# A change to a kernel

A Trainium2 kernel in raw Bass. Each change is traced through the code before it is run; then its result is given, and at the end why.

## The inputs

From the reference program:

~~~python
D_MODEL = 1024
BATCH = 1
SEQ = 512
DEPTH = 1
N_HEADS_A = 8
HEAD_DIM_A = 64
ROT_DIM = HEAD_DIM_A // 4
ROPE_THETA = 500000.0
N_HEADS_IDX = 8
HEAD_DIM_IDX = 64
TOPK_MAX = 256
Q_BLOCK = 128
N_HEADS_R = 4
HEAD_DIM_RK = 128
HEAD_DIM_RV = 256
RET_CHUNK = 128
RET_THETA = 10000.0
D_FF = 2816
NORM_EPS = 1e-6
NEG = -1e30
SPLIT_SIZES = (
    N_HEADS_A * HEAD_DIM_A,
    N_HEADS_A * HEAD_DIM_A,
    N_HEADS_A * HEAD_DIM_A,
    N_HEADS_IDX * HEAD_DIM_IDX,
    HEAD_DIM_IDX,
    N_HEADS_IDX,
    N_HEADS_R * HEAD_DIM_RK,
    N_HEADS_R * HEAD_DIM_RK,
    N_HEADS_R * HEAD_DIM_RV,
    N_HEADS_R * HEAD_DIM_RV,
    D_MODEL,
    D_MODEL,
)
D_IN = sum(SPLIT_SIZES)
D_MIX = D_MODEL
NSA_HEADS = 8
NSA_KV_GROUPS = 2
NSA_HEAD_DIM = 64
NSA_HPG = NSA_HEADS // NSA_KV_GROUPS
CMP_BLOCK = 32
CMP_STRIDE = 16
CMP_HIDDEN = 256
SLC_BLOCK = 64
SLC_TOPK = 8
WINDOW = 512
FORCE_SCORE = 1e4
GLA_HEADS = 4
GLA_DK = 64
GLA_DV = 128
GLA_GATE_RANK = 16
GLA_TAU = 16.0
def setup_inputs(seed=0):
    out = dict(first_inputs(seed))
    for name, value in second_inputs(seed + 1).items():
        if name != "x":
            out[name + "_2"] = value
    return out
def setup_inputs(seed=0):
    import zlib
    import numpy as np
    out = dict(_drawn_inputs(seed))
    spreads = {}
    factors = {'b_ada': 4.107,
     'norm1_w': 7.286,
     'gn_w': 8.0,
     'norm2_w': 7.428,
     'nsa_q_norm_2': 8.0,
     'nsa_k_norm_2': 8.0,
     'cmp_pos_k_2': 8.0,
     'cmp_pos_v_2': 2.724,
     'gla_b_gate_2': 2.895,
     'conv_b_2': 4.06,
     'gla_out_norm_2': 2.957}
    for name, (base, spread) in spreads.items():
        noise = np.random.default_rng([zlib.crc32(name.encode()), seed]).standard_normal(out[name].shape)
        drawn = base * np.exp(spread * noise) if base else spread * noise
        out[name] = __import__('jax').numpy.asarray(drawn.astype(out[name].dtype))
    for name, factor in factors.items():
        out[name] = (out[name] * factor).astype(out[name].dtype)
    return out
~~~

## The kernel

This version passes the check below. Parts that the changes do not touch are left out, as marked.

~~~python
import numpy as np
import concourse.bass as bass
from concourse import mybir
from contextlib import ExitStack
S, D, P, T = 512, 1024, 128, 4
FF = 2816
NEG = -1e30
GONE = -3e38
def const_columns():
    f = np.float32
    p = np.arange(P)
    tri = np.where(p[None, :] <= p[:, None], 0.0, NEG)
# ... lines 13 to 19 left out
    after = (same & (p[:, None] > p[None, :])).astype(f)
# ... lines 21 to 49 left out
def weight_plan():
    plan = []
    def block(key, w, rows, cols, kt=2, first=0, among=None, start=0):
        for j, k in enumerate(range(first, first + rows, kt)):
            plan.append((key, j, w, k, min(kt, first + rows - k), cols))
            if among and j >= start:
                plan.append(among.pop(0))
    def ada(groups, kt):
        return [(f"ada{g}", k, "w_ada", k, kt, [(g * 1024, 1024)]) for g in groups for k in range(0, 8, kt)]
    def w_in(names, among=None):
        at = {"ik": 2048, "iq": 1536, "qa": 0, "ka": 512, "va": 1024, "qr": 2120, "kr": 2632, "vr0": 3144, "vr1": 3656,
              "gr0": 4168, "gr1": 4680, "ga0": 5192, "ga1": 5704, "gb0": 6216, "gb1": 6728}
        for n in names.split():
            block(n, "w_in", 8, [(at[n], 72 if n == "ik" else 512)], 8 if n == "ik" else 2, among=among)
    plan += [("ada01", k, ("w_ada", "w_ada"), 0, 8, [(P * k, P), (D + P * k, P)]) for k in range(8)]
    w_in("ik iq qr kr vr0 vr1 qa ka va gr0 gr1")
    w_in("ga0 ga1 gb0 gb1", ada((2, 3), 1))
    for n in (0, 1):
        block(f"ap{n}", "w_attn_proj", 4, [(512 * n, 512)])
    among = ada((4,), 1)
    for n in (0, 1):
        block(f"rp{n}", "w_ret_proj", 8, [(512 * n, 512)], among=among, start=1 - n)
    for n in (0, 1):
        block(f"wo{n}", "w_out", 8, [(512 * n, 512)], among=among)
    among = ada((5,), 1)
    for j in range(11):
        for c in range(4):
            plan.append((f"up{j}", c, ("w_ffn_gate", "w_ffn_up"), 2 * c, 2, [(256 * j, 256), (256 * j, 256)]))
            if j > 1 and among:
                plan.append(among.pop(0))
# ... lines 80 to 90 left out
    for j in range(11):
        block(f"2up{j}", ("w_up_2", "w_up_2"), 8, [(256 * j, 256), (FF + 256 * j, 256)])
# ... lines 93 to 96 left out
NR, NH, NP = 4, 4, 8
SEVEN = ("dn", "2dn")
GROUPS = [("7", 0), ("7", 1), ("1", 0), ("1", 1), ("7", 2), ("1", 2)] + [(z, u) for z in "25634" for u in range(3)]
# ... lines 100 to 123 stand in the diff
    def mark(self, *events):
        self.n += 1
        for ev in events:
            assert self.known or ev not in self.at, ev
            assert not self.known or self.at[ev] == self.n, ev
            self.at[ev] = self.n
        return self.sem, 1
    def of(self, event):
        return self.sem, (self.at[event] if self.known else 1)
    def now(self):
        return self.sem, self.n
    def settle(self):
        self.n, self.known = 0, True
class On:
    def __init__(self, eng):
        self.eng, self.seen = eng, {}
    def wait_ge(self, sem, value):
        if value > self.seen.get(sem.name, 0):
            self.seen[sem.name] = value
            self.eng.wait_ge(sem, value)
# ... lines 144 to 149 left out
class Weave:
    def __init__(self, ticks, begin):
        self.ticks, self.begin, self.k, self.due, self.sides = ticks, begin, 0, [], []
    def steps(self, name):
        while self.k < len(self.ticks) and self.ticks[self.k][0] == name:
            self.begin(self.k)
            yield self.ticks[self.k][1]
            self.k += 1
            self.run(self.k)
            for entry in list(self.sides):
                if self.k % entry[1] == 0 and next(entry[0], "end") == "end":
                    self.sides.remove(entry)
    def run(self, upto):
        while ready := [x for x in self.due if x[0] <= upto]:
            self.due.remove(ready[0])
            ready[0][1]()
    def after(self, n, f):
        self.due.append((self.k + n, f))
    def beside(self, side, every=1):
        self.sides.append([side, every])
    def settle(self):
        self.run(1 << 30)
    def finish(self):
        self.settle()
        for entry in list(self.sides):
            for _ in entry[0]:
                self.settle()
            self.sides.remove(entry)
        self.settle()
def schedule(chunks):
    place = {(c[0], c[1]): i for i, c in enumerate(chunks)}
    ticks = []
# ... lines 182 to 190 left out
    def up(prefix):
# ... lines 192 to 199 left out
    for key in "qr kr vr0 vr1 qa ka va".split():
# ... lines 201 to 206 left out
    tile("ga0", ["ga0"], 4, 2)
    for key in "ga1 gb0".split():
        tok(key, 4)
    tile("gb1", ["gb1"], 4, 2)
# ... lines 211 to 213 left out
    for key in ("rp1", "wo0", "wo1"):
# ... lines 215 to 227 left out
    sums = {i for i, c in enumerate(chunks) if c[0].startswith("ada")}
    ring = place["2ck", 0]
    plain = [i for i in range(ring) if i not in sums]
    rank = {i: n for n, i in enumerate(plain)}
    avail, at, slot, before = [(v, None) for v in range(NH)], NP, {}, {}
    hi_at, done, load_at = ([[] for _ in range(len(ticks) + 2)] for _ in range(3))
    lows, used, load = [], set(range(NP)), NP + NR
    for k, (name, what, i, last) in enumerate(ticks):
        if k and name == "up" and ticks[k - 1][0] == "wo1":
            avail += [(v, place["wo1", 1]) for v in (NH, NH + 1)]
        if k and name == "2wg" and ticks[k - 1][0] == "2wn":
            avail += [(v, place["2wn1", 1]) for v in (NH, NH + 1)]
        here = max(n for n, p in enumerate(plain) if p <= i)
# ... lines 241 to 243 left out
        while at < ring and at - NR in used:
            if at in sums:
                done[k].append(at)
                used.add(at)
            elif at in rank:
                while avail and avail[0][0] >= NH and not (place["up0", 0] <= at < place["2kv", 0] or at >= place["2up0", 0]):
                    avail.pop(0)
# ... lines 251 to 255 left out
                slot[at], before[at] = avail.pop(0)
                hi_at[k].append(at)
                if at > i:
                    lows.append(at)
                else:
                    done[k].append(at)
                    used.add(at)
            at += 1
        assert i not in rank or i in slot, (name, what)
        if last and i in rank:
            avail.append((slot[i], i))
        while load < ring and load - NR in used:
            load_at[k].append(load)
            load += 1
    assert at == ring
    return place, ticks, hi_at, done, load_at, slot, before
def program(nc, x_in, cst_in, prm_in, bc_in, brow_in, wst, down_in, out):
    f32, f32r = mybir.dt.float32, mybir.dt.float32r
    ALU, ACT, AX = mybir.AluOpType, mybir.ActivationFunctionType, mybir.AxisListType
    MUL, ADD, SUB, MAX, MIN = ALU.mult, ALU.add, ALU.subtract, ALU.max, ALU.min
    CO, NCST = offsets([(k, v.shape[1]) for k, v in const_columns().items()])
# ... lines 277 to 283 stand in the diff
        offs.append(offs[-1] + P * n * (c[2] is not None))
    ctx = ExitStack()
    with ctx:
        def sb(name, shape, dt=f32):
            return ctx.enter_context(nc.sbuf_tensor(name, shape, dt))
        def sem(name):
            return ctx.enter_context(nc.semaphore(name))
# ... lines 291 to 300 left out
        X = sb("X", [P, T, D])
# ... lines 302 to 305 left out
        CST = sb("CST", [P, NCST])
# ... lines 307 to 310 left out
        ST = sb("ST", [P, 640])
# ... lines 312 to 314 left out
        sums_dram = nc.dram_tensor("sums_dram", (len(SEVEN), 4, 11, P, 512), f32, kind="Internal").ap()
        bank = [ctx.enter_context(nc.psum_tensor(f"bank{i}", [P, 512], f32)) for i in range(8)]
        dense, small = Count(sem("s_dense")), Count(sem("s_small"))
        w_hi, act = Count(sem("s_w_hi")), Count(sem("s_act"))
        w_lo, dve = Count(sem("s_w_lo")), Count(sem("s_dve"))
        pool = Count(sem("s_pool"))
        counts = (dense, small, w_hi, act, w_lo, dve, pool)
        s_raw = [sem(f"s_raw{i}") for i in range(NR)]
# ... lines 323 to 329 stand in the diff
        def C(name, a=0, n=None):
            o, w = CO[name]
            return CST[:, o + a:o + (w if n is None else a + n)]
# ... lines 333 to 343 left out
        def stream(i):
# ... lines 345 to 347 left out
            n = SEVEN.index(key[:-1])
            w = down_in[n].rearrange("(k p) n -> p k n", p=P)
            if key[-1] in SUMMED:
                kept = sums_dram[n, SUMMED.index(key[-1])].rearrange("a p c -> p a c")
# ... lines 352 to 354 left out
        def part_of_raw(i):
            to = raw[:, i % NR, 0:widths[i]]
            return to.rearrange("p (k n) -> p k n", k=2) if chunks[i][2] is None and widths[i] == 1024 else to
# ... lines 358 to 362 left out
        def last_sum(g):
            return dve.of(("sum", max(i for i, c in enumerate(chunks) if c[0] == f"ada{g}")))
# ... lines 365 to 415 left out
        LEAST, SUMS = ST[:, 576:592], ST[:, 592:608]
# ... lines 417 to 421 left out
        SGR = [A(11264 + 512 * i, 512) for i in range(4)]
# ... lines 423 to 436 left out
        TN = [A(7264 + 512 * i, 512) for i in range(4)]
# ... lines 438 to 441 left out
        FULL = {n: CST[:, o0 + 1024 * i:o0 + 1024 * i + 1024].rearrange("p (l g n) -> p l g n", l=16, g=2) for i, n in enumerate("kv")}
        SR = [A(9312 + 256 * i, 256).rearrange("p (j v) -> p j v", j=2) for i in range(4)]
        AT = CST[:, o0 + 1024:o0 + 1536]
        TL = A(1632, 512)
# ... lines 446 to 461 left out
        SUMT = CST[:, o0:o0 + 2048]
        SUMMED = "6547"
        BANKS = {z: b for zs, b in (("74", (4, 5)), ("16", (6, 7)), ("2", (0, 1)), ("53", (2, 3))) for z in zs}
        PART = {"1": 0, "5": 0, "7": 1, "6": 1, "2": 2, "3": 2, "4": 3}
        BLOCK = {"dn": "up", "2dn": "2up"}
# ... lines 467 to 476 stand in the diff
            i = LEFT_IN[n]
            if i > 4:
                return [LEFTS[:, o:o + 1024] for o in (2048 * i - 6144, 2048 * i - 5120)]
            return [EF[:, 0:1024] if i == 0 else h[:, 2 * i - 2:2 * i, :].rearrange("p a s -> p (a s)") for EF, h in ((EHF, Hh), (ELF, Hl))]
        def left(z, p, r):
            a = 256 * (p % 4) + 128 * r
            return [x[:, a:a + 128] for x in split_left(GROUPS.index((z, p // 4)))]
        def left_ready(key, n):
# ... lines 485 to 488 left out
            return dve.of((BLOCK[key], "act", 2 * last + 1) if z in "24" else (key, "left sum", z, u))
        def left_free(key, n):
            if LEFT_IN[n] > 4:
                return dve.of((key, "left", 19))
# ... lines 493 to 501 left out
        class Attention:
            def __init__(self, tag, branches, scr, pt, tbank, vbanks, both):
                self.tag, self.scr, self.pt, self.sbanks, self.tbank, self.vbanks, self.both = tag, scr, pt, [4, 5], tbank, vbanks, both
                self.units = [(i, hps, br) for i, sets in enumerate((((0, 1, 2, 3),), ((0, 1), (2, 3)), ((0,), (1,), (2,), (3,)), ((0,), (1,), (2,), (3,))))
                              for hps in sets for br in branches]
                self.first, self.last = branches[0], branches[-1]
                self.base = [sum(2 * len(hps) for _, hps, _ in self.units[:u]) % 16 for u in range(len(self.units))]
# ... lines 509 to 515 left out
        def tensor_program(e, on):
            w = Weave(ticks, lambda k: None)
# ... lines 518 to 532 left out
            def turn(b, srcs, ready, event):
# ... lines 534 to 537 left out
                x.then_inc(*small.mark(event))
# ... lines 539 to 582 left out
            def column_sum(g, b):
# ... lines 584 to 588 left out
                x.then_inc(*small.mark(("summed", g)))
                free[b] = dve.of(("mod", g))
            def row_sum(g, banks):
# ... lines 592 to 596 left out
                x.then_inc(*small.mark(("summed", g)))
# ... lines 598 to 670 left out
            def index():
                for _ in range(12):
                    yield
                for i in (1, 2, 3):
                    n = (i + 1) * P
                    for hps in {1: ((0, 1, 2, 3),), 2: ((0, 1), (2, 3)), 3: ((0,), (1,), (2, 3))}[i]:
                        on.wait_ge(*act.of(("iq", "T", i)))
                        on.wait_ge(*dve.of(("ik", "T")))
                        for b in {index_bank(i, hp, j)[0] for hp in hps for j in (0, 1)}:
                            claim(b)
                        for hp in hps:
                            for j in (0, 1):
                                r = half(j)
                                b, o = index_bank(i, hp, j)
                                x = mm(bank[b][:, o:o + n], iqT[r, hp, tok(i)], ikT[r, 0:n], True, True)
                                x.then_inc(*small.mark(("index", i, 2 * hp + j)))
                                free[b] = act.of(("relu", i, 2 * hp + j))
                        for _ in hps:
                            yield
                            yield
                            if i > 1:
                                yield
# ... lines 693 to 703 left out
            def retention():
                for t in range(T):
                    for hp in (0, 1):
# ... lines 707 to 712 left out
                        x.then_inc(*small.mark(("inner", t, hp)))
# ... lines 714 to 716 left out
                        on.wait_ge(*dve.of(("inner", t, hp)))
# ... lines 718 to 808 left out
            by_tile("ga0", ["ga0"], 8, WIDE, H1, lambda t, n: act.of(("ga0", t)), lambda t: w.finish() if t == 0 else None, 2, True)
# ... lines 810 to 819 left out
            by_tile("gb1", ["gb1"], 8, WIDE, H1, lambda t, n: act.of(("gb1", t)), flip=True)
# ... lines 821 to 827 left out
            by_tile("rp1", ["rp1"], 8, WIDE, HY, lambda t, n: dve.of(("rp1", t)), flip=True)
# ... lines 829 to 833 left out
            by_tile("wo0", ["wo0"], 8, merged, HM, lambda t, n: dve.of(("wo0", t)))
            by_tile("wo1", ["wo1"], 8, merged, HM, lambda t, n: dve.of(("wo1", t)), lambda t: w.after(TURN[t], lambda: norm_turn("n2", t)))
            def up(prefix, tag, freed, fourth=None):
# ... lines 837 to 860 left out
            def seven(key, freed, each=lambda s: None):
                for s, z, g, rows in w.steps(key):
                    i = place[key + z, g]
                    on.wait_ge(*w_lo.of(i))
                    on.wait_ge(*dve.of((key, "left", GROUPS.index((z, g // 2)))))
# ... lines 866 to 1112 left out
        def scalar_program(e, on):
            early = set()
# ... lines 1115 to 1196 left out
            def index():
                for _ in range(12):
                    yield
                for i in (1, 2, 3):
                    n = (i + 1) * P
                    for h in range(8):
                        m = 8 * (i - 1) + h
                        on.wait_ge(*small.of(("index", i, h | 2 if i == 1 else h)))
                        if m >= 2:
                            on.wait_ge(*dve.of(("score", m - 2)))
                        b, o = index_bank(i, h // 2, h % 2)
                        e.activation(RL[m % 2][:, 0:n], bank[b][:, o:o + n], ACT.Relu, scale=0.125).then_inc(*act.mark(("relu", i, h)))
                        yield
                        if i > 1 and h % 2:
                            yield
# ... lines 1212 to 1318 left out
            for t, _, j in w.steps("ga0"):
                if j == 3:
# ... lines 1321 to 1324 left out
                    on.wait_ge(*dense.of(("ga0", t, 0)))
                    e.activation(sga[:, t, :], bank[t % 2][:, :], ACT.Sigmoid).then_inc(*act.mark(("ga0", t)))
# ... lines 1327 to 1335 left out
            for t, n, j in w.steps("gb1"):
                if j == 3:
                    on.wait_ge(*dense.of(("gb1", t, 0)))
                    e.activation(sgb[:, 4 + t, :], bank[t][:, :], ACT.Sigmoid).then_inc(*act.mark(("gb1", t)))
# ... lines 1340 to 1348 left out
            def merged_high(*ks):
                for k in ks:
                    on.wait_ge(*dve.of(("m", k)))
                    on.wait_ge(*(dense.of(("ap1", T - 1)) if k < 4 else dense.of(("rp1", T - 1, 0))))
                    e.activation((Ah if k < 4 else Hh)[:, k, :], sga[:, k, :], ACT.Copy).then_inc(*act.mark(("m", "high", k)))
            for j, t in w.steps("rp0"):
                if j == 3:
                    w.after(2, lambda t=t: merged_high(t))
            for t, n, j in w.steps("rp1"):
# ... lines 1358 to 1360 left out
            for _ in w.steps("wo0"):
# ... lines 1362 to 1369 left out
            def left_high(key, n, freed=None):
# ... lines 1371 to 1373 left out
                e.activation(hi[:, 0:256 * x.shape[1]].rearrange("p (a q) -> p a q", q=256), x, ACT.Copy).then_inc(*act.mark((key, "left", n)))
            for j, a, c in w.steps("up"):
# ... lines 1376 to 1381 left out
                if c == 3 and (j or a):
                    for m in (0, 1):
                        k = 2 * j + m
                        on.wait_ge(*dense.of(("up", j, m)))
                        if k >= 4:
                            on.wait_ge(*dve.of(("up", "act", k - 4)))
                        e.activation(SGR[k % 4], bank[up_bank(j, m)][:, :], ACT.Silu).then_inc(*act.mark(("up", "gate", k)))
            def after_dn(t):
                def root():
# ... lines 1391 to 1393 left out
                    on.wait_ge(*dve.of(("dn", "left", 20)))
# ... lines 1395 to 1398 left out
            def take(z, event, to, ready):
                for r in (0, 1):
                    on.wait_ge(*dense.of(("dn", z, r)))
                    on.wait_ge(*ready(r))
                    e.activation(to[r], bank[BANKS[z][r]][:, :], ACT.Copy).then_inc(*act.mark(("dn", event, r)))
            for s, z, g, rows in w.steps("dn"):
# ... lines 1405 to 1424 left out
            for t, _, j in w.steps("2kv"):
                if j == 3:
                    on.wait_ge(*dense.of(("2kv", t, 0)))
                    on.wait_ge(*dve.of(("dn", "left", 20)))
# ... lines 1429 to 1548 left out
            for j, a, c in w.steps("2up"):
# ... lines 1550 to 1555 left out
                if c == 3 and (j or a):
                    cw = W("cw").rearrange("p (w c) -> p w c", w=3)
                    for m in (0, 1):
                        for half in (0, 1):
                            ch, y = 22 * half + 2 * j + m, (4 * j + 2 * m + half) % 5
                            n = 4 * j + 2 * m + half
                            on.wait_ge(*dense.of(("2up", j, m + 2 * half)))
                            if n >= 5:
                                on.wait_ge(*dve.of(("2up", "act", (n - 5) // 2)))
                            e.activation(CV[y], bank[up_bank(j, m + 2 * half)][:, :], ACT.Identity, scale=cw[:, 2, ch:ch + 1], bias=W("cb", ch, 1)).then_inc(*act.mark(("2up", "tap", ch)))
                        k = 2 * j + m
                        g = (4 * j + 2 * m) % 5
                        on.wait_ge(*dve.of(("2up", "conv", k)))
                        e.activation(CV[g], CV[g], ACT.Silu).then_inc(*act.mark(("2up", "gate", k)))
# ... lines 1570 to 1572 left out
        def vector_program(e, on):
            early = set()
            def consume(i):
                if i in early:
                    return
                early.add(i)
                key, k, n = chunks[i][0], chunks[i][1], width(i)
                if key.startswith("ada"):
                    g = int(key[3:])
                    on.wait_ge(*landed(i))
                    on.wait_ge(*(row_ready[g] if k == 0 else dve.now()))
                    acc = ACC[:, g % 2, :]
                    e.scalar_tensor_tensor(out=acc, in0=raw[:, i % NR, 0:n], scalar=SC[:, k:k + 1], in1=acc, op0=MUL, op1=ADD).then_inc(*dve.mark(("sum", i)))
# ... lines 1586 to 1601 stand in the diff
                    on.wait_ge(*small.of(("summed", g - 2)))
                e.memset(ACC[:, g % 2, :], 0.0).then_inc(*dve.mark(("open", g)))
                row_ready[g] = (s_row[g % 2], 16 * (g // 2))
            def tt(o, a, b, op, *events):
                return e.tensor_tensor(o, a, b, op).then_inc(*dve.mark(*events))
# ... lines 1607 to 1609 left out
            def stt(o, a, s, b, op0, op1, *events):
                return e.scalar_tensor_tensor(out=o, in0=a, scalar=s, in1=b, op0=op0, op1=op1).then_inc(*dve.mark(*events))
# ... lines 1612 to 1617 left out
            def own():
                on.wait_ge(*dve.now())
# ... lines 1620 to 1636 left out
            def norm_low(tag, t):
                full, _ = norm_full(tag, t)
                for n in (0, 1):
                    hi = Hh[:, 4 * n:4 * n + 4, tok(t)]
                    on.wait_ge(*act.of((tag, "high", t, n)))
                    tt(Hl[:, 4 * n:4 * n + 4, tok(t)], full[:, 512 * n:512 * n + 512].rearrange("p (j q) -> p j q", j=4), hi.bitcast(f32), SUB, *[(tag, "low", t)] * n)
# ... lines 1643 to 1678 left out
            def take_columns(g, to, b):
                on.wait_ge(*small.of(("summed", g)))
# ... lines 1681 to 1683 left out
            def take_rows(g, banks, *ready):
                on.wait_ge(*small.of(("summed", g)))
# ... lines 1686 to 1754 left out
            def index():
                for _ in range(12):
                    yield
                for i in (1, 2, 3):
                    n, acc = (i + 1) * P, MASK[i]
                    for h in range(8):
                        m = 8 * (i - 1) + h
                        on.wait_ge(*act.of(("relu", i, h)))
                        wt = IW[:, i, h:h + 1]
                        if h == 0:
                            ts(acc, RL[m % 2][:, 0:n], wt, None, MUL, None, ("score", m))
                        else:
                            own()
                            stt(acc, RL[m % 2][:, 0:n], wt, acc, MUL, ADD, ("score", m))
                        yield
                        if i > 1 and h % 2:
                            yield
                    own()
                    tt(acc[:, i * P:n], acc[:, i * P:n], C("cm", 384, 128), ADD, ("scored", i))
                    scored.add(i)
# ... lines 1775 to 1815 left out
            def retention():
                on.wait_ge(s_bc, 16)
                for t in range(T):
                    for hp in (0, 1):
                        hs, p, pc = (2 * hp, 2 * hp + 1), 2 * t + hp, slice(256 * hp, 256 * hp + 256)
                        on.wait_ge(*small.of(("inner", t, hp)))
# ... lines 1822 to 1864 left out
            def attention(a, mask, mready, coef, cready):
# ... lines 1866 to 1880 left out
                def scale(u):
# ... lines 1882 to 1884 left out
                    sums = SUMS[:, a.base[u]:a.base[u] + 2 * n]
# ... lines 1886 to 1935 left out
            for t, _, j in w.steps("ga0"):
# ... lines 1937 to 1947 left out
            for _ in w.steps("gb1"):
# ... lines 1949 to 1962 left out
            def merge(n, t, group):
                s, a = sgb[:, 4 * n + t, :], sga[:, 4 * n + t, :]
                on.wait_ge(*dense.of(group))
# ... lines 1966 to 1969 left out
            def merged_low(*ks):
                for k in ks:
                    h, l = (Ah, Al) if k < 4 else (Hh, Hl)
                    on.wait_ge(*act.of(("m", "high", k)))
                    tt(l[:, k, :], sga[:, k, :], h[:, k, :].bitcast(f32), SUB, ("m", "low", k))
            for j, t in w.steps("rp0"):
                if j == 3:
                    merge(0, t, ("rp0", t))
                    w.after(3, lambda t=t: merged_low(t))
            for t, n, j in w.steps("rp1"):
                if j == 3:
                    merge(1, t, ("rp1", t, 0))
# ... lines 1982 to 1984 left out
            def gains2():
                take_columns(4, MC[:, 24:32], 7)
                own()
                stt(MC[:, 24:32], MC[:, 24:32], 1.0, W("n2"), ADD, MUL, ("n2 gains",))
            w.after(4, gains2)
            def residual(tmp, group, n, t, b, read, event, again=None):
                on.wait_ge(*dense.of(group))
# ... lines 1992 to 1995 left out
                xs = X[:, t, 512 * n:512 * n + 512]
                tt(xs, xs, tmp, ADD, event)
# ... lines 1998 to 2005 left out
            def left_difference(key, p):
                own()
                row = ACTV[:, 2 * p, :]
                tt(row[:, 256:512], row[:, 0:256], row[:, 256:512], SUB, (key, "difference", p))
# ... lines 2010 to 2017 stand in the diff
                hi, lo = (part[:, 0:256 * x.shape[1]].rearrange("p (a q) -> p a q", q=256) for part in split_left(n))
                tt(lo, x, hi.bitcast(f32), SUB, (key, "left", n))
            def left_work(key, s):
# ... lines 2021 to 2024 left out
            for j, a, c in w.steps("up"):
# ... lines 2026 to 2033 left out
                if c == 3 and (j or a):
                    for m in (0, 1):
                        k = 2 * j + m
                        on.wait_ge(*act.of(("up", "gate", k)))
                        on.wait_ge(*dense.of(("up", j, m + 2)))
                        tt(ACTV[:, k, :], SGR[k % 4], bank[up_bank(j, m + 2)][:, :], MUL, ("up", "act", k))
                        if m == 0:
                            left_difference("dn", j)
            def after_dn(t):
                def last_norm():
# ... lines 2044 to 2046 left out
                    stt(X[:, t, :], X[:, t, :], ss, BC[:, :], MUL, MUL, ("last", "x", t))
# ... lines 2048 to 2051 left out
            def gated(to, n, t, *events):
                own()
                tt(to, to, G[:, 512 * n:512 * n + 512], MUL)
                own()
                xs = X[:, t, 512 * n:512 * n + 512]
# ... lines 2057 to 2063 stand in the diff
                    if s == 20:
                        on.wait_ge(*act.of(("dn", "p1", r)))
                        added(SGR[r], SGR[r], "2", r, "c11 2")
                        gated(SGR[r], 0, r, ("dn", "c11", r))
                    if s == 26:
                        on.wait_ge(*act.of(("dn", "p7", r)))
# ... lines 2070 to 2076 stand in the diff
                        added(A(13312, 512), SGR[r], "3", r, "c12 3")
                        gated(A(13312, 512), 1, r, ("dn", "x", r))
                        after_dn(r)
                    if s == (42, 47)[r]:
                        added(SGR[r], SGR[r], "4", r, "c21 4")
                        gated(SGR[r], 0, 2 + r, ("dn", "x", 2 + r))
                        after_dn(2 + r)
            def keys(name):
# ... lines 2085 to 2087 left out
                def root():
                    on.wait_ge(*act.of((name, "square")))
                    fold(ss, sq.rearrange("p (n d) -> p n d", d=64), ADD, (name, "sum"))
# ... lines 2091 to 2116 left out
            def full(t, i):
# ... lines 2118 to 2120 left out
                for par in (0, 1):
                    r = slice(64 * par, 64 * par + 64)
                    for half in (0, 1):
                        n0, n1 = max(8 * t - half, 0), min(8 * t + 8 - half, 31)
                        a0 = n0 + half - 8 * t
                        pv = W("pe" + n, 8 * half, 8)[r, :].unsqueeze(2).unsqueeze(3).broadcast_to([64, 8, 2, n1 - n0])
                        tt(FULL[n][r, 8 * half:8 * half + 8, :, n0:n1], src[r, :, :, a0:a0 + n1 - n0, par], pv, ADD, *[("full", t, i)] * (par and half))
            for n in "kv":
                for g in (0, 1):
                    e.memset(FULL[n][:, :, g, 31:32], 0.0).then_inc(*dve.mark(*[("pads",)] * ((n, g) == ("v", 1))))
            for t, _, j in w.steps("2kv"):
                if j == 3:
                    w.after(4 + t, lambda t=t: full(t, 0))
# ... lines 2134 to 2140 left out
            def compressed():
# ... lines 2142 to 2159 left out
                stt(sq, n3, 1.0 / 64, n3, MUL, MUL)
# ... lines 2161 to 2252 left out
            for t, _, j in w.steps("2nq"):
                if j == 3:
                    t3, ss = TN[t].rearrange("p (h d) -> p h d", h=8), ST[:, 592 + 8 * t:600 + 8 * t]
# ... lines 2256 to 2283 left out
            def linear():
# ... lines 2285 to 2288 left out
                for v in range(T + 1):
# ... lines 2290 to 2308 left out
                    t3 = TL.rearrange("p (h v) -> p h v", h=4)
# ... lines 2310 to 2341 left out
            for t, n, j in w.steps("2wn"):
                if j == 1:
                    xs = X[:, t, 512 * n:512 * n + 512]
                    on.wait_ge(*dense.of(("2wn", t, n)))
                    tt(xs, xs, bank[(2 * t + n) % 4][:, :], ADD, ("2wn", t, n))
            w.finish()
            for t, n, j in w.steps("2wg"):
                if j == 1:
                    xs = X[:, t, 512 * n:512 * n + 512]
                    on.wait_ge(*dense.of(("2wg", t, n)))
                    own()
                    tt(xs, xs, bank[(2 * t + n) % 4][:, :], ADD, ("2wg", t, n))
# ... lines 2354 to 2358 left out
            for j, a, c in w.steps("2up"):
# ... lines 2360 to 2365 left out
                if c == 3 and (j or a):
                    for m in (0, 1):
                        k, ys = 2 * j + m, []
                        for half in (0, 1):
                            ch, y, b = 22 * half + k, CV[(4 * j + 2 * m + half) % 5], bank[up_bank(j, m + 2 * half)]
                            ys.append(y)
                            on.wait_ge(*act.of(("2up", "tap", ch)))
                            stt(y[:, 1:512], b[:, 0:511], cw[:, 1, ch:ch + 1], y[:, 1:512], MUL, ADD)
                            own()
                            stt(y[:, 2:512], b[:, 0:510], cw[:, 0, ch:ch + 1], y[:, 2:512], MUL, ADD, ("2up", "conv", ch))
                        on.wait_ge(*act.of(("2up", "gate", k)))
                        own()
                        tt(ACTV[:, k, :], ys[0], ys[1], MUL, ("2up", "act", k))
                        if m == 0:
                            left_difference("2dn", j)
            def add_product(z, event, r, h, n):
# ... lines 2382 to 2388 stand in the diff
                left_work("2dn", s)
                if s in ADDED_AT:
                    z, event, h, n = ADDED_AT[s]
                    for r in (0, 1):
                        add_product(z, event, r, h, n)
                if s == 44:
# ... lines 2395 to 2400 stand in the diff
                on.wait_ge(*pool.now())
                e.tensor_tensor(ss, ss, C("mh")[0:ss.shape[0], 0:ss.shape[1]], ALU.pow).then_inc(*pool.mark(event))
            for t in range(T):
                root(ST[:, 16 + t:17 + t], act.of(("n1", "mean", t)), ("n1", "root", t))
            for t in range(T):
                for hp in (0, 1):
                    on.wait_ge(*dve.of(("stats", t, hp)))
                    if t:
                        on.wait_ge(*act.of(("yr", hp, t - 1)))
                    s, q = 12 + 4 * hp, 20 + 2 * hp
# ... lines 2411 to 2418 stand in the diff
                        root(ST[:, 20 + u:21 + u], act.of(("last", "mean", u)), ("last", "root", u))
                root(ST[:, 16 + t:17 + t], act.of(("n3", "mean", t)), ("n3", "root", t))
            for name in ("ks", "kw"):
                root(ST[:, 48:56], dve.of((name, "sum")), (name, "root"))
            for t in range(T):
                if t == 2:
                    root(ST[0:64, 60:61], dve.of(("csum",)), ("croot",))
                root(ST[:, 592 + 8 * t:600 + 8 * t], dve.of(("nq", "sum", t)), ("nq", "root", t))
# ... lines 2427 to 2430 left out
        def sync_program(e, on):
            def load(i):
                prev = i - NR
                if prev >= NP:
                    key, p = chunks[prev][0], chunks[prev][1]
                    if key.startswith("ada"):
                        on.wait_ge(*dve.of(("sum", prev)))
                    else:
                        on.wait_ge(*w_lo.of(prev))
                key, p = chunks[i][0], chunks[i][1]
# ... lines 2441 to 2457 stand in the diff
            def compression(c):
                for m, n in enumerate("kv"):
                    i = place["2c" + n, c]
# ... lines 2461 to 2463 left out
            early = CO["dmask"][0]
# ... lines 2465 to 2469 left out
            e.dma_start(CST[:, 0:early], cst_in[:, 0:early]).then_inc(s_cst, 16)
# ... lines 2471 to 2473 left out
            load(place["iq", 0])
            land(1)
            load(place["ik", 0])
            land(2)
            load(place["iq", 1])
# ... lines 2479 to 2481 left out
            for k in range(4):
                on.wait_ge(*small.of(("mod rows", k)))
                land(k + 4)
                if k == 0:
                    load(place["iq", 2])
            on.wait_ge(s_prm, 16)
            e.dma_start(PRMT[:, now:NPRM], prm_in[:, now:NPRM]).then_inc(s_prm, 16)
            e.dma_start(CST[:, early:NCST], cst_in[:, early:NCST]).then_inc(s_cst2, 16)
            e.dma_start(BC[:, :], bc_in[0]).then_inc(s_bc, 16)
            for name in dict.fromkeys(tk[0] for tk in ticks):
                for what in w.steps(name):
                    if name == "ga0" and what == (0, 0, 3):
                        on.wait_ge(*small.of(("a1", "value", len(att1.units) - 1)))
                        e.dma_start(BC[:, :], bc_in[1]).then_inc(s_bc, 16)
                    if name == "rp1" and what[2] == 3:
# ... lines 2497 to 2503 left out
                    if (name, what) == ("2kw", (1, 1)):
                        on.wait_ge(*dve.of(("ks", "sum")))
# ... lines 2506 to 2515 left out
                    if name == "2dn" and what[0] in FINISHED:
                        event, rows, h, n = FINISHED[what[0]]
                        for r in rows:
                            on.wait_ge(*dve.of(("2dn", event, r)))
                            e.dma_start(out[tok(2 * h + r), 512 * n:512 * n + 512], X[:, 2 * h + r, 512 * n:512 * n + 512]).then_inc(s_out, 16)
            on.wait_ge(s_out, 16 * 2 * T)
        engines = (tensor_program, scalar_program, vector_program, pool_program, sync_program)
# ... lines 2523 to 2561 left out
    for _, _, w, k, kt, cr in weight_plan():
# ... lines 2563 to 2585 left out
~~~

## The check

Each version is built for the chip and then run in the instruction-level simulator with its race detector on. The run must end, and the outputs must be finite and agree with the reference within bounds. A version can fail by a data race, a semaphore race, a deadlock, NaN or inf, wrong values, a read of memory that it has not written, or a refusal by the build. The simulator fills memory that was never written with NaN and refuses most reads of bytes that still belong to an earlier tile.

## Change 1, to the kernel above

~~~diff
--- before.py
+++ after.py
@@ -100,24 +100,9 @@
 def seven_order():
     steps = [(z, g, (0, 1)) for z, u in GROUPS if z != "4" for g in (2 * u, 2 * u + 1)] + [("4", g, (r,)) for r in (0, 1) for g in range(6)]
     return [(s, *step) for s, step in enumerate(steps)]
-EARLY = ("ga0", "ga1", "gb0", "gb1", "ap0", "ap1", "rp0", "rp1", "wo0")
+PAIRS = [(0, 1), (2, 3), (4, 5), (6, 7), (8, 9), (10,)]
 def seven_parts(key):
     return [(key + z, g, None, 0, 1 if g == 5 else 2, [(0, 512)]) for _, z, g, rows in seven_order() if 0 in rows]
-def summing(ticks):
-    load, add, store = ([[] for _ in range(len(ticks) + 2)] for _ in range(3))
-    todo = [(key, p) for key in SEVEN for p in range(11)]
-    early = [k for k, t in enumerate(ticks) if t[0] in EARLY]
-    late = [k for k, t in enumerate(ticks) if t[0] == "up" and t[1][0] > 0]
-    for among, every, after in ((early, 12, 6), (late, 10 / 3, 2)):
-        for n in range(int((len(among) - after - 2) / every) + 1):
-            k = int(n * every)
-            if todo:
-                pair = todo.pop(0)
-                load[among[k]].append(pair)
-                add[among[k + after]].append(pair)
-                store[among[k + after]].append(pair)
-    assert not todo
-    return load, add, store
 class Count:
     def __init__(self, sem):
         self.sem, self.n, self.at, self.known = sem, 0, {}, False
@@ -277,7 +262,6 @@
     PO, NPRM = offsets(PRM)
     chunks = weight_plan()
     place, ticks, hi_at, done_at, load_at, slot, before = schedule(chunks)
-    pair_load_at, pair_sum_at, pair_store_at = summing(ticks)
     widths = [c[4] * sum(n for _, n in c[5]) for c in chunks]
     offs = [0]
     for c, n in zip(chunks, widths):
@@ -323,7 +307,7 @@
         s_row = [sem(f"s_row{i}") for i in range(2)]
         s_pre = [sem(f"s_pre{i}") for i in range(4)]
         s_cst, s_cst2, s_prm, s_bc, s_out = (sem(n) for n in ("s_cst", "s_cst2", "s_prm", "s_bc", "s_out"))
-        s_pair, s_sums = sem("s_pair"), sem("s_sums")
+        s_halves, s_added, s_sums = sem("s_halves"), sem("s_added"), sem("s_sums")
         s_in = [sem(f"s_in{t}") for t in range(T)]
         s_cw = [sem(f"s_cw{i}") for i in range(3)]
         s_x = [sem(f"s_x{t}") for t in range(T)]
@@ -467,10 +451,10 @@
         SPLIT_AT = {**{2 * n - 7: n for n in range(4, 15)}, 25: 15, 27: 16, 29: 17, 31: 19, 32: 18, 33: 20}
         LEFT_IN = [*range(5)] * 3 + [1, 2, 3, 5, 0, 6]
         SUMS_AT = {2: ("6", 0), 4: ("6", 1), 6: ("6", 2), 8: ("5", 0), 9: ("5", 1), 10: ("5", 2), 12: ("3", 0), 14: ("3", 1), 16: ("3", 2)}
+        def summed(key, u):
+            return 6 * SEVEN.index(key) + u
         def stored(key, p):
-            return s_sums, 16 * (11 * SEVEN.index(key) + p + 1)
-        def pair_in(key, p):
-            return s_pair, 16 * (11 * SEVEN.index(key) + p + 1)
+            return s_sums, 64 * (summed(key, min(p // 2, 5)) + 1)
         def group(z, u):
             return A(4096 * u, 4096 if u < 2 else 3072).rearrange("p (a s) -> p a s", s=1024)[:, :, 256 * PART[z]:256 * PART[z] + 256]
         def split_left(n):
@@ -1586,16 +1570,7 @@
                     return
                 on.wait_ge(*w_hi.of(i))
                 e.tensor_tensor(LO[slot[i]][:, 0:n], raw[:, i % NR, 0:n], HI[slot[i]][:, 0:n].bitcast(f32), SUB).then_inc(*w_lo.mark(i))
-            def right_sums(key, p):
-                b11, b12, b21, b22 = (SUMT[:, 512 * q:512 * q + 512] for q in range(4))
-                on.wait_ge(*pair_in(key, p))
-                tt(b22, b22, b12, SUB)
-                own()
-                tt(b12, b12, b11, SUB)
-                tt(b11, b11, b22, ADD)
-                own()
-                tt(b21, b21, b11, SUB, ("right sums", key, p))
-            w = Weave(ticks, lambda k: [[consume(i) for i in done_at[k]], [right_sums(*pair) for pair in pair_sum_at[k]]])
+            w = Weave(ticks, lambda k: [consume(i) for i in done_at[k]])
             row_ready = {}
             def open_sum(g):
                 if g >= 4:
@@ -2010,8 +1985,10 @@
             def left_sum(key, z, u):
                 on.wait_ge(*dve.of((key, "left", GROUPS.index({"6": ("7", u), "5": ("1", u), "3": ("2", u)}[z]))))
                 own()
-                a, b = {"6": (group("4", u), group("7", u)), "5": (group("1", u), group("6", u)), "3": (group("2", u), group("6", u))}[z]
-                tt(group(z, u), a, b, ADD if z == "5" else SUB, (key, "left sum", z, u))
+                if z == "6":
+                    stt(group(z, u), group("7", u), -1.0, group("4", u), MUL, SUB, (key, "left sum", z, u))
+                else:
+                    tt(group(z, u), group({"5": "1", "3": "2"}[z], u), group("6", u), ADD, (key, "left sum", z, u))
             def left_low(key, n):
                 on.wait_ge(*act.of((key, "left", n)))
                 x = group(*GROUPS[n])
@@ -2057,7 +2034,11 @@
                 tt(xs, xs, to, ADD, *events)
             def added(to, a, z, r, event):
                 on.wait_ge(*dense.of(("dn", z, r)))
-                tt(to, a, bank[BANKS[z][r]][:, :], ADD, ("dn", event, r))
+                b = bank[BANKS[z][r]][:, :]
+                if z in "53":
+                    tt(to, b, a, SUB, ("dn", event, r))
+                else:
+                    tt(to, a, b, ADD, ("dn", event, r))
             for s, z, g, rows in w.steps("dn"):
                 left_work("dn", s)
                 for r in (0, 1):
@@ -2070,7 +2051,7 @@
                         added(SGR[2 + r], SGR[2 + r], "5", r, "v")
                     if s == 34 - r:
                         on.wait_ge(*act.of(("dn", "u", r)))
-                        tt(SGR[2 + r], SGR[2 + r], SGR[r], ADD)
+                        tt(SGR[2 + r], SGR[2 + r], SGR[r], SUB)
                         gated(SGR[2 + r], 1, 2 + r)
                     if s == 35:
                         own()
@@ -2382,7 +2363,7 @@
                 on.wait_ge(*dense.of(("2dn", z, r)))
                 own()
                 xs = X[:, 2 * h + r, 512 * n:512 * n + 512]
-                tt(xs, xs, bank[BANKS[z][r]][:, :], ADD, ("2dn", event, r))
+                tt(xs, xs, bank[BANKS[z][r]][:, :], SUB if z in "76" and n == 1 else ADD, ("2dn", event, r))
             ADDED_AT = {14: ("7", "c22 7", 1, 1), 16: ("1", "c11 1", 0, 0), 20: ("2", "c11", 0, 0), 26: ("5", "c22 5", 1, 1),
                         32: ("6", "c12 6", 0, 1), 33: ("6", "c21 6", 1, 0), 34: ("6", "c22", 1, 1), 38: ("3", "c12", 0, 1)}
             for s, z, g, rows in w.steps("2dn"):
@@ -2395,6 +2376,33 @@
                     add_product("4", "c21", 0, 1, 0)
             add_product("4", "c21", 1, 1, 0)
         def pool_program(e, on):
+            def right_sums(key, u):
+                ps, g = PAIRS[u], summed(key, u)
+                n, m = len(ps), SEVEN.index(key)
+                t1, t3 = (SUMT[:, o:o + 512 * n].rearrange("p (k c) -> p k c", k=n) for o in (0, 1024))
+                quarters = down_in[m].rearrange("(a q p) (h c) -> q h p a c", q=2, p=P, h=2)[:, :, :, ps[0]:ps[-1] + 1, :]
+                def store(z, t):
+                    e.dma_start(sums_dram[m, SUMMED.index(z), ps[0]:ps[-1] + 1].rearrange("a p c -> p a c"), t).then_inc(s_sums, 16)
+                if g == 0:
+                    on.wait_ge(*dve.of(("inner", T - 1, 1)))
+                else:
+                    on.wait_ge(s_sums, 64 * g)
+                e.dma_start(t3, quarters[1, 1]).then_inc(s_halves, 16)
+                e.dma_start(t1, quarters[0, 1]).then_inc(s_halves, 16)
+                on.wait_ge(s_halves, 32 * (g + 1))
+                e.dma_start(t3, quarters[0, 1], accum_op=ADD).then_inc(s_added, 16)
+                e.dma_start(t1, quarters[0, 0], accum_op=ADD).then_inc(s_added, 16)
+                on.wait_ge(s_added, 64 * g + 32)
+                store("7", t3)
+                store("5", t1)
+                on.wait_ge(s_sums, 64 * g + 32)
+                e.dma_start(t1, quarters[1, 1], accum_op=ADD).then_inc(s_added, 16)
+                on.wait_ge(s_added, 64 * g + 48)
+                store("6", t1)
+                on.wait_ge(s_sums, 64 * g + 48)
+                e.dma_start(t1, quarters[1, 0], accum_op=ADD).then_inc(s_added, 16)
+                on.wait_ge(s_added, 64 * g + 64)
+                store("4", t1)
             def root(ss, ready, event):
                 on.wait_ge(*ready)
                 e.tensor_scalar(ss, ss, 1e-6, None, ADD).then_inc(*pool.mark())
@@ -2411,8 +2419,14 @@
                     e.tensor_scalar(STAT[:, q:q + 2], STAT[:, s:s + 4].rearrange("p (h c) -> p h c", c=2)[:, :, 1], 1e-6, None, ADD).then_inc(*pool.mark())
                     on.wait_ge(*pool.now())
                     e.tensor_tensor(STAT[:, q:q + 2], STAT[:, q:q + 2], C("mh", 0, 2), ALU.pow).then_inc(*pool.mark(("dev", t, hp)))
+            for u in range(6):
+                right_sums("dn", u)
+            for u in (0, 1):
+                right_sums("2dn", u)
             for t in range(T):
                 root(ST[:, 16 + t:17 + t], act.of(("n2", "mean", t)), ("n2", "root", t))
+            for u in (2, 3, 4, 5):
+                right_sums("2dn", u)
             for t in range(T):
                 if t != 1:
                     for u in (0, 1) if t == 0 else (t,):
@@ -2441,17 +2455,8 @@
                 if key[:-1] in SEVEN and key[-1] in SUMMED:
                     on.wait_ge(*stored(key[:-1], min(2 * p + 1, 10)))
                 e.dma_start(part_of_raw(i), stream(i)).then_inc(s_raw[i % NR], 16)
-            def pair_load(key, p):
-                if (key, p) == (SEVEN[0], 0):
-                    on.wait_ge(*dve.of(("inner", T - 1, 1)))
-                else:
-                    on.wait_ge(s_sums, stored(key, p)[1] - 16)
-                e.dma_start(SUMT.rearrange("p (k n) -> p k n", k=2), down_in[SEVEN.index(key)].rearrange("(k p) n -> p k n", p=P)[:, 2 * p:2 * p + 2, :]).then_inc(s_pair, 16)
-            def pair_store(key, p):
-                on.wait_ge(*dve.of(("right sums", key, p)))
-                e.dma_start(sums_dram[SEVEN.index(key), :, p].rearrange("q p c -> p q c"), SUMT.rearrange("p (q c) -> p q c", q=4)).then_inc(s_sums, 16)
             FINISHED = {24: ("c11", (0, 1), 0, 0), 38: ("c22", (0, 1), 1, 1), 41: ("c12", (0, 1), 0, 1), 46: ("c21", (0,), 1, 0), 47: ("c21", (1,), 1, 0)}
-            w = Weave(ticks, lambda k: [[load(i) for i in load_at[k]], [pair_store(*pair) for pair in pair_store_at[k]], [pair_load(*pair) for pair in pair_load_at[k]]])
+            w = Weave(ticks, lambda k: [load(i) for i in load_at[k]])
             def row(g):
                 on.wait_ge(*dve.of(("open", g)))
                 e.dma_start(ACC[0:1, g % 2, :], brow_in[g:g + 1, :]).then_inc(s_row[g % 2], 16)
~~~

### Trace

1. Hunks in order.
- `EARLY` and `summing` go; `PAIRS` comes: five pairs of blocks and `(10,)`.
- The call to `summing(ticks)` goes.
- `s_pair` is replaced by `s_halves` and `s_added`; `s_sums` stays.
- `summed` is new; `stored` counts 64 per pair; `pair_in` goes.
- The vector `right_sums` on `SUMT` goes.
- `left_sum`: group 6 becomes an `stt` with -1; groups 5 and 3 use ADD.
- `added`: `b - a` for z in "53".
- Step `34 - r`: ADD becomes SUB.
- `add_product`: SUB for z in "76" with n == 1.
- A pool `right_sums`: loads, accumulating DMAs and stores over `SUMT`, `down_in`, `sums_dram`.
- Twelve calls of it in `pool_program`.
- The sync `pair_load` and `pair_store` go.

2. Legality and shapes. The accumulating DMAs are issued from the pool engine; the Trainium skill, "DMA: Bandwidth & Descriptors", states that accumulation during a DMA is available on GpSimd only. `down_in` has 2816 rows = 11·2·128, so a = 11 and c = 512. `quarters[q, h]` is [128, n, 512]; `t1` is columns 0..512n of `SUMT`, `t3` is 1024..1024+512n, inside 2048 and disjoint for n ≤ 2. The store view `sums_dram[m, z, ps]` as "p a c" matches. One semaphore is added, which is small.

3. Right sums, old. `b11, b12, b21, b22` were `SUMT` quarters 0..3, stored to `SUMMED` = "6547". b22 ← b22−b12; b12 ← b12−b11; b11 ← b11+(b22−b12); b21 ← b21−b11new. So R7 = B22−B12, R5 = B12−B11, R6 = B11−B12+B22, R4 = B21−R6.
New: R7' = B22+B12, R5' = B12+B11, R6' = B11+B12+B22, R4' = R6'+B21. With B12 replaced by −B12 =: b, R7' = R7(b), R5' = −R5(b), R6' = R6(b), and R4' = B21+R6(b), which differs from the old form in a sign on R6.

4. Left operands. `left_difference` leaves A11−A21 in part 1 of row 2p (tokens 0:256 minus 256:512). `PART` gives L1 = A11, L7 = A11−A21, L2 = A12, L4 = A22. Old: L6 = A22−A11+A21, L5 = A11+L6 = A21+A22, L3 = A12−L6. New: L6' = (−1·L7) − L4 = −A11+A21−A22. L5' = A11+L6' = A21−A22. L3' = A12+L6' = A12−A11+A21−A22. These equal the old forms with A22 negated for 6 and 5, while L3' is the sum where the old was the difference.

5. The "2dn" combination, from `ADDED_AT`. Products 1, 2, 3 use plain weights; the old scheme fixes them: P1 = A11B11, P2 = A12B21, and the old C12 = P1+P6+P5+P3-type sum needs R3 = B22. `ADDED_AT` and the `add_product("4", "c21", ...)` calls print c22 ← 7, 5, 6; c12 ← 6, 3; c21 ← 6, 4; c11 ← 1, 2. Does the old c21 = P6+P4+… close? P6 = (A21+A22−A11)(B11−B12+B22), P7 = (A11−A21)(B22−B12), P4 = A22(B21−B11+B12−B22), P1 = A11B11. P1+P6+P7+P4 gives A11: B11−B11+B12−B22+B22−B12 = 0; A21: B11; A22: B21. So c21 needs P1 and P7 as well, which `ADDED_AT` does not list: how P1 and P7 reach the other quarters lies in tensor lines left out (`BANKS` puts 7 and 4 in banks 4, 5 and 1 and 6 in banks 6, 7, and 5 and 3 in banks 2, 3). The printed sharing fits accumulation in the bank: bank16 holds P1+P6 at event 6, bank74 holds P7+P4 at event 4, bank53 holds P5+P3 at event 3. The old sums confirm it: c21 = (P1+P6)+(P7+P4), c22 = P7+P5+(P1+P6), c12 = (P1+P6)+(P5+P3).

6. New values under that reading. U = P1+P6' = A11B11 + (−A11+A21−A22)(B11+B12+B22): A11: −B12−B22; A21: +R6'; A22: −R6'.
- c21 = U + P7' + P4' (n = 0, ADD). P7' = (A11−A21)(B12+B22), P4' = A22(R6'+B21). A11: 0; A21: B11; A22: B21. Correct.
- c22 = −P7' + P5' − U. P5' = (A21−A22)(B11+B12). A11: −(B12+B22)+(B12+B22) = 0; A21: B12+B22+B11+B12−R6' = B12; A22: −B11−B12+R6' = B22. Correct.
- c12 = −U + P5' + P3', P3' = (A12−A11+A21−A22)B22. A11: B12+B22−B22 = B12; A12: B22; A21: −R6'+B11+B12+B22 = 0; A22: R6'−B11−B12−B22 = 0. Correct.
- c11 is unchanged (n = 0).

7. The "dn" combination. At s = 26 `SGR[2+r]` holds "p7"; `added(..., "5")` gives P5'−P7'. At `34 - r` the line subtracts `SGR[r]` ("u" = U): P5'−P7'−U = c22. At s = 35 `added(A(13312, 512), SGR[r], "3")` gives bank53 − U = c12. The last `added(..., "4")` gives U + bank74 = c21. The signs agree with step 6. The changed signs in the intermediate sums change rounding only slightly.

8. Semaphores, trip g = 0. Two loads raise `s_halves` to 32, and the wait asks 32, the full count. Two accumulates raise `s_added` to 32; the wait is 32. Stores 7 and 5 give `s_sums` 32; the wait of 32 precedes the next accumulate into `t1`. Then `s_added` 48, store 6, `s_sums` 48, accumulate, `s_added` 64, store 4, `s_sums` 64. Trip g = 5 (n = 1): waits 320, 192, 352, 352, 368, 368, 384. Trip 11 ends with `s_sums` at 768. Every pool wait equals the total issued so far, so no partial count can meet it. The loads of trip g follow `s_sums ≥ 64g`, which covers all stores reading `t1` and `t3`.

9. The sync wait. `stored(key, min(2p+1, 10))` gives 64·(6m + p + 1); p = 5 gives 10 // 2 = 5. Can later increments fill that count? Stores of trip g+1 are issued only after the pool saw `s_sums ≥ 64(g+1)`, so the value 64(g+1) is reached only by trips 0..g. Chunk p reads blocks 2p, 2p+1, which trip u = p wrote. The order holds.

10. Deadlock and `SUMT` ownership. The first trip waits on `("inner", T-1, 1)` as the old first load did. It stands after the "dev" roots; the DMAs depend on no other engine afterwards, so the n2 roots are only delayed. The "2dn" trips 2..5 follow the n2 roots and precede the "last" and n3 roots. `AT` and `FULL` alias `CST` from `o0`. The printed memset of `FULL` pads and `full` come in the vector program after the "dn" steps, whose `last_norm` uses the "last" roots; the wait on those roots (lines 2044 to 2046) is left out. Does the pool wait for the final store 4 of trip 11, which reads `t1`? No printed pool line waits for 768; sync waits for it only at load of "2dn" chunk p = 5, late. In the old code the last `pair_store` likewise had no printed wait before the writes to `FULL`, but that does not close it. `FULL["k"]` covers `o0..o0+1024`, holding `t1` columns 0..512 for trip 11. The memset writes g, n = 31 columns inside that range, and `full` writes it too. A closing line would be a vector wait on `s_sums` through `stored`; none is printed, and lines 2048 to 2051, 2091 to 2116 and 2118 to 2120 are left out. Such a use of `stored("2dn", 10)` would become 768 and still cover it. In the old code the same final store needed such a wait to pass the detector, and `stored` keeps its signature and meaning, so any such wait is carried over.

11. Weighing. The arithmetic closes in all four quarters, the counts are exact, and the accumulate is on the permitted engine. The riskiest new access is the accumulate into `t1` after a store reads it, closed by `on.wait_ge(s_sums, 64 * g + 32)` and `64 * g + 48`. The remaining risk is the reuse of `SUMT` by `FULL` after the last store, whose deciding lines are left out, with a semaphore complaint on shared counts behind it. The forecast is a pass.

Verdict before the run: it passes the check (chance of passing: 66 in 100).

### Result

The version failed with a data race.

~~~text
RaceCondition: Single-core race (core 0)
WRITE(CST) without proper synchronization with prior op READ(CST) that updates s_sums to 768, but this WRITE only waited on s_sums >= 752. The prior op is SDMA packets on SWDGE queue 0 (qPoolDynamic) engines 0,1,2,3,4,5,6,7,8,9,10,11,12,13,14,15 (#119 on engine 0).
Prior Instruction I-3072 :  PL DMACopy wait:S[s_added]>=768 out=[dt.float32@sums_dram_set+4980736:[[512, 128], [1, 512]]] in=[dt.float32@CST_set+272:[[3510, 128], [1, 512]]] queue=qPoolDynamic mode=Copy oob_is_err=True cce_op=AluOpType.bypass single_packet=False ant_dge_precooked=False  update:S[s_sums]+=16
Current Instruction I-4842 : DVE Memset out=[dt.float32@CST_set+303:[[3510, 128], [64, 16]]] mode=Const constant=0  update:S[s_dve]++1
~~~

## Trying a fix

The current instruction, the DVE memset at `CST_set+303`, writes the first pad column of `FULL["k"]`, 31 past 272. The prior one is the pool's final `store("4", t1)`: it starts after `s_added` 768, reads `t1` from 272, and raises `s_sums` to 768. In trip g = 11 the last pool wait on `s_sums` is 64 * 11 + 48 = 752, so later pool events, likely the "last" roots, carry only 752 to the vector engine. No following trip waits for 64 * 12. Step 10 noticed the missing wait but assumed an older one was carried over. The change set this off by moving the stores into the pool's `right_sums`. The memset needs the full count 768. A direct vector wait supplies it before any `FULL` write and rests on no left-out event; `full` follows it.

~~~diff
--- before.py
+++ after.py
@@ -2107,4 +2107,5 @@
                         pv = W("pe" + n, 8 * half, 8)[r, :].unsqueeze(2).unsqueeze(3).broadcast_to([64, 8, 2, n1 - n0])
                         tt(FULL[n][r, 8 * half:8 * half + 8, :, n0:n1], src[r, :, :, a0:a0 + n1 - n0, par], pv, ADD, *[("full", t, i)] * (par and half))
+            on.wait_ge(*stored("2dn", 10))
             for n in "kv":
                 for g in (0, 1):
~~~

`stored("2dn", 10)` gives 64 * (6 + 5 + 1) = 768, the final total, which only the completed last store can reach. All `FULL` writes stand behind it in vector order. The pool needs no later vector event to finish trip 11, so no cycle appears, and no count shifts. What remains is a left-out alias of `t1` written by another engine without following the vector wait, or a value error that the race hid; the algebra closes, so a pass is likely. Chance of passing: 85 in 100.

The patched version passed the check.

The run confirms that a full-count wait before the memsets satisfies the race detector; it was not run on a chip. The patch cures the fault and keeps the change whole. It also holds back the two memsets on `FULL["v"]`, which do not need it: they lie past `t1`, in `t3`'s range, whose last store 752 already covers, and could stand before the wait (not run). The run does not prove that the 752 came through the "last" roots, a guess at left-out lines marked as likely.

## Why change 1 failed

The Trainium skill, "DMA: Bandwidth & Descriptors": the full completion count is the ordering a kernel author has. Before the change, later weight loads followed the last store on the sync queue; in one ring a later write comes after an earlier read, which likely protected these lines (not run). On a chip, in the failing version, no wait stops the zeros from reaching `sums_dram`; how often the timing allows it is not run.

The trace in hindsight. Step 10 reached the right pair and released it. It supposed an unseen vector wait on `stored`, "so any such wait is carried over". It never asked what else ordered the old store, nor weighed that the change moved it from the sync queue, with many later loads, to the end of the pool's DMAs. Step 11 then ranked a closed access as the riskiest. The counts of steps 8 and 9 hold. The suspected semaphore complaint did not appear: the patched version keeps the same shared counts and passes.

To carry over. When a chain of DMAs on a scratch buffer moves to another queue, follow the last trip's final store: find what orders it before the next writer of the aliased bytes, such as a wait for its full count or a wait for a later DMA whose writes follow its reads in the same rings, and do not assume that the old ordering moved with it.
